# A change to a kernel

A Trainium2 kernel in Tile for eight cores. Each change is traced through the code before it is run; then its result is given, and at the end why.

## The inputs

From the reference program:

~~~python
D_MODEL = 2048
BATCH = 1
SEQ = 512
DEPTH = 1
GRID_W = 64
HEAD_DIM = 128
N_Q_HEADS = 8
N_KV_HEADS = 2
Q_PER_KV = N_Q_HEADS // N_KV_HEADS
ATTN_W = N_Q_HEADS * HEAD_DIM
KV_W = N_KV_HEADS * HEAD_DIM
ROPE_THETA = 10000.0
Q_BLOCK = 128
HYENA_W = D_MODEL - ATTN_W
HYENA_GROUPS = 8
HYENA_ORDER = 2
SHORT_TAPS = 3
FILTER_EMB = 33
FILTER_HIDDEN = 64
DECAY_TARGET = 1e-2
FAST_DECAY_PCT = 0.3
SLOW_DECAY_PCT = 1.5
IN_W = (HYENA_ORDER + 1) * HYENA_W + ATTN_W + 2 * KV_W + 2 * D_MODEL
D_FF = -(-8 * D_MODEL // (3 * 256)) * 256
EPS = 1e-6
kernel_name = "hybrid_hyena_gqa_gated_encoder"
_drawn_inputs = setup_float32
def setup_float32(seed: int = 0) -> dict:
    key = jax.random.key(0)
    ks = jax.random.split(key, 32)
    f32 = jnp.float32
    def dense(k, shape, fan_in):
        return jax.random.normal(k, (DEPTH,) + shape, f32) * (fan_in ** -0.5)
    def gain(k, n):
        return 1.0 + 0.05 * jax.random.normal(k, (DEPTH, n), f32)
    def small(k, shape):
        return 0.01 * jax.random.normal(k, (DEPTH,) + shape, f32)
    return {
        "x": jax.random.normal(ks[0], (BATCH, SEQ, D_MODEL), f32),
        "mix_norm_g": gain(ks[1], D_MODEL),
        "w_in": dense(ks[2], (D_MODEL, IN_W), D_MODEL),
        "b_gate": small(ks[3], (2 * D_MODEL,)),
        "hy_conv_w": dense(ks[4], (SHORT_TAPS, (HYENA_ORDER + 1) * HYENA_W), SHORT_TAPS),
        "hy_conv_b": small(ks[5], ((HYENA_ORDER + 1) * HYENA_W,)),
        "flt_w1": dense(ks[6], (FILTER_EMB, FILTER_HIDDEN), FILTER_EMB),
        "flt_b1": small(ks[7], (FILTER_HIDDEN,)),
        "flt_w2": dense(ks[8], (FILTER_HIDDEN, FILTER_HIDDEN), FILTER_HIDDEN),
        "flt_b2": small(ks[9], (FILTER_HIDDEN,)),
        "flt_w3": dense(ks[10], (FILTER_HIDDEN, FILTER_HIDDEN), FILTER_HIDDEN),
        "flt_b3": small(ks[11], (FILTER_HIDDEN,)),
        "flt_w4": dense(ks[12], (FILTER_HIDDEN, 2 * HYENA_W), FILTER_HIDDEN),
        "flt_freq": gain(ks[13], FILTER_HIDDEN),
        "hy_bias": jax.random.normal(ks[14], (DEPTH, HYENA_W), f32),
        "q_norm_g": gain(ks[15], HEAD_DIM),
        "k_norm_g": gain(ks[16], HEAD_DIM),
        "w_br_hyena": dense(ks[17], (HYENA_W, D_MODEL), HYENA_W),
        "w_br_attn": dense(ks[18], (ATTN_W, D_MODEL), ATTN_W),
        "w_out": dense(ks[19], (D_MODEL, D_MODEL), D_MODEL),
        "ffn_norm_g": gain(ks[20], D_MODEL),
        "w_ffn_gate": dense(ks[21], (D_MODEL, D_FF), D_MODEL),
        "w_ffn_up": dense(ks[22], (D_MODEL, D_FF), D_MODEL),
        "w_ffn_down": dense(ks[23], (D_FF, D_MODEL), D_FF),
    }
def setup_float32(seed=0):
    import zlib
    import numpy as np
    out = dict(_drawn_inputs(seed))
    spreads = {}
    factors = {'b_gate': 22.102,
     'hy_conv_b': 6.436,
     'flt_b1': 8.0,
     'flt_b2': 8.0,
     'flt_b3': 8.0,
     'flt_freq': 8.0,
     'q_norm_g': 8.0,
     'k_norm_g': 8.0}
    for name, (base, spread) in spreads.items():
        noise = np.random.default_rng([zlib.crc32(name.encode()), seed]).standard_normal(out[name].shape)
        drawn = base * np.exp(spread * noise) if base else spread * noise
        out[name] = __import__('jax').numpy.asarray(drawn.astype(out[name].dtype))
    for name, factor in factors.items():
        out[name] = (out[name] * factor).astype(out[name].dtype)
    return out
def setup_inputs():
    return {k: jnp.asarray(v).astype(jnp.bfloat16) for k, v in setup_float32(0).items()}
~~~

## The kernel

This version passes the check below. Parts that the changes do not touch are left out, as marked.

~~~python
import contextlib
import math
import numpy as np
import ml_dtypes
import concourse.bass as bass
from concourse import mybir
BF = mybir.dt.bfloat16
FH = mybir.dt.float16
F32 = mybir.dt.float32
ACT = mybir.ActivationFunctionType
OP = mybir.AluOpType
AX = mybir.AxisListType
ALL8 = ("core_a", "core_b", "hbm")
EPS = 1e-6
def input_shard_spec():
    return {
        "w_br_hyena": (None, None, ALL8),
        "w_br_attn": (None, None, ALL8),
        "w_out": (None, None, ALL8),
# ... lines 20 to 22 left out
        "ffn_norm_g": (None, ALL8),
        "hy_bias": (None, ALL8),
    }
def _tables():
    n = 512
    f = np.arange(n) + 0.5
    t = np.arange(n)
    w4 = 2 * np.pi * np.outer(t + 0.5, f) / 1024.0
    wk = 2 * np.pi * np.outer(t, f) / 1024.0
    def mat(a):
        return a.reshape(4, 128, n).transpose(1, 0, 2)
    dft = np.stack([mat(np.cos(w4)), mat(np.sin(w4)), mat(np.cos(wk)), mat(np.sin(wk))], axis=1)
    dft = np.ascontiguousarray(dft).astype(ml_dtypes.bfloat16)
    pos = np.arange(n, dtype=np.float64)
    tt = pos / (n - 1)
    fb = np.linspace(1e-4, 15, 16)
    ang = (2.0 * math.pi * pos / n)[:, None] * fb[None, :]
    z = np.concatenate([tt[:, None], np.cos(ang), -np.sin(ang)], axis=-1)
    zT = np.ascontiguousarray(z.T).astype(np.float32)
    maxd = math.log(1e-2) / 0.3
    mind = math.log(1e-2) / 1.5
    deltas = np.abs(np.linspace(mind, maxd, 1024))
    dec = np.exp(-tt[:, None] * deltas[None, :])
    decb = dec.copy()
    decb[0] = 0.0
    d2 = np.stack([dec, decb], axis=1)
    d2 = d2.reshape(4, 128, 2, 8, 128).transpose(3, 1, 0, 2, 4)
    d2 = np.ascontiguousarray(d2).astype(ml_dtypes.bfloat16)
    inv = 10000.0 ** (-np.arange(0, 64, 2) / 64.0)
    row = np.repeat(np.arange(8), 64)
    col = np.tile(np.arange(64), 8)
    ar = row[:, None] * inv[None]
    ac = col[:, None] * inv[None]
    C = np.concatenate([np.cos(ar), np.cos(ar), np.cos(ac), np.cos(ac)], -1)
    S = np.concatenate([-np.sin(ar), np.sin(ar), -np.sin(ac), np.sin(ac)], -1)
    rope = np.stack([C.reshape(4, 128, 128).transpose(1, 0, 2), S.reshape(4, 128, 128).transpose(1, 0, 2)], axis=1)
    tab = np.concatenate([np.eye(128), rope.reshape(128, -1)], axis=1)
    tab = np.ascontiguousarray(tab).astype(np.float16)
    return dft, zT, d2, tab
def kernel(tc, ins, outs):
    nc = tc.nc
    V, S, G, T = nc.vector, nc.scalar, nc.gpsimd, nc.tensor
    out = outs[0]
    pid = nc.partition_id()
    dft_np, zT_np, dec_np, tab_np = _tables()
# ... lines 68 to 73 stand in the diff
    GR = [list(range(8))]
    es = contextlib.ExitStack()
    with es:
        P = es.enter_context(tc.sbuf_pool(name="persist", bufs=1))
        psM = es.enter_context(tc.psum_pool(name="psM", bufs=4))
        psA = es.enter_context(tc.psum_pool(name="psA", bufs=4))
        xgE = [P.tile([128, 8, 2, 256], BF, name=f"xgE{h}") for h in range(2)]
        ssE = [P.tile([128, 8, 2], F32, name=f"ssE{h}") for h in range(2)]
        tab = P.tile([128, 1152], FH, name="tab")
        idh = tab[:, 0:128]
        rope = tab[:, 128:1152].rearrange("p (m t d) -> p m t d", m=2, t=4)
        idf = P.tile([128, 128], F32, name="idf")
        idb = P.tile([128, 128], BF, name="idb")
        ones_b = P.tile([128, 1], BF, name="ones_b")
        ones_f = P.tile([128, 128], F32, name="ones_f")
        xoT = P.tile([128, 2, 512], BF, name="xoT")
        bg = P.tile([128, 4], F32, name="bg")
        gf = P.tile([128, 2], F32, name="gf")
        cc = es.enter_context(contextlib.ExitStack())
        A = cc.enter_context(tc.sbuf_pool(name="phase1", bufs=1))
        hT = A.tile([128, 16, 512], FH, name="hT")
        wkv = A.tile([128, 16, 64], BF, name="wkv")
        sA = A.tile([128, 16, 256], BF, name="sA")
        sB = A.tile([128, 16, 256], BF, name="sB")
        wq = sB[:, :, 128:256]
        wh = [sB[:, :, 0:128], sA[:, :, 128:256], sA[:, :, 0:128]]
        wg = [A.tile([128, 16, 256], BF, name=f"wg{g}") for g in range(2)]
        dft = A.tile([128, 2, 4, 512], BF, name="dft")
        kvr = A.tile([128, 4, 64], FH, name="kvr")
        wbh = A.tile([128, 8, 256], BF, name="wbh")
        wba = A.tile([128, 8, 256], BF, name="wba")
        wo = A.tile([128, 16, 256], BF, name="wo")
        yhE = A.tile([128, 8, 512], BF, name="yhE")
        yaE = A.tile([128, 8, 512], BF, name="yaE")
        mE = [A.tile([128, 8, 2, 256], BF, name=f"mE{h}") for h in range(2)]
        thg = A.tile([128, 4, 512], BF, name="thg")
        yh = A.tile([128, 512], BF, name="yh")
# ... lines 111 to 118 stand in the diff
        colx = contextlib.ExitStack()
        col = colx.enter_context(
            tc.collective(
                replica_groups=GR,
                shared_outs=[h3E[:], kvE[:], yhE[:], yaE[:], mE[0][:], mE[1][:], xgE[0][:], xgE[1][:], ssE[0][:], ssE[1][:]],
                sems=11,
            )
        )
        def gather(c, dst, src, sem, pat="R p f -> S p R f", wait=True):
            inc = c.remote_dma_broadcast_einops(dst, src, remote_sem=sem, repeat=pat)
            if wait:
                c.wait_inc(sem, inc, acquire=[dst])
            return inc
# ... lines 132 to 214 stand in the diff
        cwb = A.tile([128, 3, 3], BF, name="cwb")
        cbb = A.tile([128, 3], BF, name="cbb")
# ... lines 217 to 317 stand in the diff
            V.tensor_tensor(t0[:], src[:], tab[:, 0], OP.mult)
            sv = src[:].rearrange("p t (a s d) -> p (t a) s d", a=2, s=2)
            tv = tab[:, 1].rearrange("p t (a s d) -> p (t a) s d", a=2, s=2)
            ov = t1[:].rearrange("p t (a s d) -> p (t a) s d", a=2, s=2)
            for s in range(2):
                V.tensor_tensor(ov[:, :, s], sv[:, :, 1 - s], tv[:, :, s], OP.mult)
            V.tensor_tensor(dst[:], t0[:], t1[:], OP.add)
        rq = W.tile([128, 4], F32, name="rq")
        V.tensor_scalar(rq[:], qsq[:], 1.0 / 128, EPS, OP.mult, OP.add)
        G.tensor_tensor(rq[:], rq[:], pw[:, 0:4], OP.pow)
        qr = W.tile([128, 4, 128], FH, name="qr")
        rope_apply(qs, rt[:, 0], qr, "q")
        V.tensor_scalar(rq[:], rq[:], 128.0**-0.5, None, OP.mult)
        g2 = V.snap((pid // 4) * 2) if hasattr(V, "snap") else (pid // 4) * 2
        ko = W.tile([128, 4, 128], FH, name="ko")
        vo = W.tile([128, 4, 128], FH, name="vo")
        V.tensor_copy(ko[:].rearrange("p t (r d) -> p r t d", r=2), kvE[:, bass.ds(g2, 2)])
        V.tensor_copy(vo[:].rearrange("p t (r d) -> p r t d", r=2), kvE[:, bass.ds(g2 + 4, 2)])
        ksq = W.tile([128, 4], F32, name="ksq")
        for t4 in range(4):
            S.activation(jq[:], ko[:, t4], ACT.Square, accum_out=ksq[:, t4 : t4 + 1])
        V.tensor_scalar(ksq[:], ksq[:], 1.0 / 128, EPS, OP.mult, OP.add)
        G.tensor_tensor(ksq[:], ksq[:], pw[:, 0:4], OP.pow)
        kn = ko
        for t4 in range(4):
            V.tensor_scalar(kn[:, t4], ko[:, t4], ksq[:, t4 : t4 + 1], None, OP.mult)
        kro = W.tile([128, 4, 128], FH, name="kro")
        rope_apply(kn, rt[:, 1], kro, "k")
        qT = W.tile([128, 512], FH, name="qT")
        kT = W.tile([128, 512], FH, name="kT")
        for src, dst, eng in ((qr, qT, S), (kro, kT, V)):
            pt = psA.tile([128, 4, 128], FH, name="ptq", tag="aux")
            for t4 in range(4):
                T.transpose(pt[:, t4], src[:, t4], idh)
            if eng is S:
# ... lines 353 to 408 stand in the diff
        for m in range(2):
            pU = psA.tile([128, 4, 128], F32, name="pU", tag="aux")
            for fc in range(4):
                for t4 in range(4):
                    T.matmul(pU[:, fc], dft[:, m, t4, fc * 128 : (fc + 1) * 128], zt[:, t4], start=t4 == 0, stop=t4 == 3)
            if m == 0:
                S.copy(U[:, m], pU[:])
            else:
                V.tensor_copy(U[:, m], pU[:])
        t0 = dkv[:, 4]
        t1 = dkv[:, 5]
        t2 = dkv[:, 6]
        t3 = dkv[:, 7]
        V.tensor_tensor(t0, U[:, 0], Kf[:, 0], OP.mult)
        V.tensor_tensor(t1, U[:, 1], Kf[:, 1], OP.mult)
        V.tensor_tensor(Yf[:, 0], t0, t1, OP.add)
        V.tensor_tensor(t2, U[:, 1], Kf[:, 0], OP.mult)
        V.tensor_tensor(t3, U[:, 0], Kf[:, 1], OP.mult)
        V.tensor_tensor(Yf[:, 1], t2, t3, OP.subtract)
        pC = psA.tile([128, 512], F32, name="pC", tag="aux")
        for m in range(2):
            for fc in range(4):
                T.matmul(pC[:], Yf[:, m, fc], dft[:, m, fc], start=(m == 0 and fc == 0), stop=(m == 1 and fc == 3))
        bz = W.tile([128, 512], F32, name="ac")
        V.tensor_scalar(bz[:], z[:], hb[:], None, OP.mult)
# ... lines 434 to 446 stand in the diff
            for c in range(2):
                pa = psM.tile([128, 256], F32, name="pa", tag="mm")
                for k in range(8):
                    T.matmul(pa[:], wba[:, k, c * 128 : (c + 1) * 128], yaE[:, k, ts_], start=k == 0, stop=k == 7)
# ... lines 451 to 459 stand in the diff
        R2 = [P.tile([128, 256], F32, name=f"R2{h}") for h in range(2)]
        for hf in range(2):
            ts_ = slice(hf * 256, hf * 256 + 256)
            xg = P.tile([128, 2, 256], BF, name=f"xg{hf}")
            sqs = []
            pss = psA.tile([128, 2], F32, name="pss", tag="aux")
            for c in range(2):
                po = psM.tile([128, 256], F32, name="po", tag="mm")
                for k in range(16):
                    T.matmul(po[:], wo[:, k, c * 128 : (c + 1) * 128], mE[hf][:, k // 2, k % 2], start=k == 0, stop=k == 15)
                x1 = P.tile([128, 256], F32, name=f"x1{c}")
                V.scalar_tensor_tensor(x1[:], po[:], 0.5, xoT[:, c, ts_], OP.mult, OP.add)
                S.activation(xg[:, c], x1[:], ACT.Copy, scale=gf[:, c : c + 1])
                sq = P.tile([128, 256], BF, name=f"sq{c}")
                S.activation(sq[:], x1[:], ACT.Square)
                sqs.append(sq)
                V.tensor_copy(x1h[:, c, ts_], x1[:])
                V.tensor_tensor(x1l[:, c, ts_], x1[:], x1h[:, c, ts_], OP.subtract)
            for b in range(2):
                for c in range(2):
                    T.matmul(
                        pss[:, b : b + 1], sqs[c][:, b * 128 : b * 128 + 128], ones_b[:], start=c == 0, stop=c == 1
# ... lines 482 to 484 left out
            i1 = gather(col, xgE[hf][:], xg[:], col.sems[5 + hf], "R p c f -> S p R c f", wait=False)
            i2 = gather(col, ssE[hf][:], sso[:], col.sems[5 + hf], "R p f -> S p R f", wait=False)
            col.wait_inc(col.sems[5 + hf], i1 + i2, acquire=[xgE[hf][:], ssE[hf][:]])
        colx.close()
        B = es.enter_context(tc.sbuf_pool(name="phase2", bufs=1, reuse_waits="tile"))
        wd = B.tile([128, 44, 256], BF, name="wd")
        gt = A.tile([128, 16, 512], BF, name="hT")
        gw = [A.tile([128, 16, 256], BF, name="sA"), A.tile([128, 16, 256], BF, name="wg0"), gt[:, :, 0:256]]
        uw = [A.tile([128, 16, 256], BF, name="sB"), A.tile([128, 16, 256], BF, name="wg1"), gt[:, :, 256:384]]
        hid = [
            [A.tile([128, 8, 2, 256], BF, name=n) for n in ("yhE", "yaE")],
            [A.tile([128, 8, 2, 256], BF, name=n) for n in ("mE0", "mE1")],
        ]
        hid[0].append(A.tile([128, 8, 1, 256], BF, name="wbh"))
        hid[1].append(A.tile([128, 8, 1, 256], BF, name="wba"))
        hmx = [B.tile([128, 9, 256], BF, name=f"hmx{h}") for h in range(2)]
        oE = [A.tile([128, 2, 8, 256], BF, name=n) for n in ("dft", "wo")]
        wgv = ins["w_ffn_gate"][0].rearrange("(k p) c -> p k c", p=128)
        wuv = ins["w_ffn_up"][0].rearrange("(k p) c -> p k c", p=128)
# ... lines 504 to 509 left out
        wdv = ins["w_ffn_down"][0].rearrange("(r q) c -> r q c", r=8)
        for r in range(8):
            nc.sync.dma_start(wd[:, r * 5 : r * 5 + 5], wdv[r, 0:640].rearrange("(c p) n -> p c n", p=128))
        for s in range(2):
            nc.sync.dma_start(
                wd[s * 64 : s * 64 + 64, 40:44],
                ins["w_ffn_down"][0].rearrange("(j s q) c -> s q j c", j=4, s=2)[s, 640:704],
            )
        c2 = es.enter_context(
            tc.collective(
                replica_groups=GR,
                shared_outs=[t[:] for t in hid[0] + hid[1] + hmx + oE],
                sems=11,
            )
        )
        def norm_scale(hf):
            rs = B.tile([128, 4], F32, name=f"rs{hf}")
# ... lines 527 to 533 stand in the diff
                T.matmul(pR[:, b], ones_f[:], dg[:, b], start=True, stop=True)
            V.tensor_copy(R2[hf][:], pR[:].rearrange("p b t -> p (b t)"))
        def proj(w, lo, hf):
            p = psM.tile([128, 256], F32, name="pf2", tag="mm")
            for k in range(16):
                T.matmul(p[:], w[:, k, lo : lo + 128], xgE[hf][:, k // 2, k % 2], start=k == 0, stop=k == 15)
            return p
        ho = [A.tile([128, 8, 256], BF, name=n) for n in ("kvE", "thg")]
        def pair(c, hf):
            p = proj(gw[c // 2], (c % 2) * 128, hf)
            t = B.tile([128, 256], F32, name=f"ft{c % 2}")
            V.tensor_tensor(t[:], p[:], R2[hf][:], OP.mult)
            s = B.tile([128, 256], F32, name=f"fs{c % 2}")
            S.activation(s[:], t[:], ACT.Silu)
            p = proj(uw[c // 2], (c % 2) * 128, hf)
            u = B.tile([128, 256], F32, name=f"fu{c % 2}")
            V.tensor_tensor(u[:], p[:], R2[hf][:], OP.mult)
# ... lines 551 to 565 stand in the diff
                if j == 0 and hf == 1:
                    norm_scale(1)
                sem = c2.sems[3 * hf + j]
                pair(2 * j, hf)
                if j < 2:
                    pair(2 * j + 1, hf)
                    gather(c2, hid[hf][j][:], ho[hf][:, 2 * j : 2 * j + 2], sem, "R p c f -> S p R c f")
                else:
                    mixed(hf)
                    i1 = gather(c2, hid[hf][2][:], ho[hf][:, 4:5], sem, "R p c f -> S p R c f", wait=False)
                    i2 = gather(c2, hmx[hf][0:64, 1:9], ho[hf][0:64, 5], sem, "R p f -> S p R f", wait=False)
                    i3 = gather(c2, hmx[hf][64:128, 0:8], ho[hf][64:128, 5], sem, "R p f -> S p R f", wait=False)
                    c2.wait_inc(sem, i1 + i2 + i3, acquire=[hid[hf][2][:], hmx[hf][:]])
        def down(hf, b, lo, n, oo):
            tl = slice(b * 128, b * 128 + 128)
            tg = slice(hf * 256 + b * 128, hf * 256 + b * 128 + 128)
            p = psM.tile([128, n], F32, name="pd", tag="mm")
            cs = slice(lo, lo + n)
            first = True
            for c in range(5):
                for r in range(8):
                    T.matmul(p[:], hid[hf][c // 2][:, r, c % 2, tl], wd[:, r * 5 + c, cs], start=first, stop=False)
                    first = False
            for j in range(4):
                T.matmul(p[:], hmx[hf][:, 2 * j + 1, tl], wd[:, 40 + j, cs], start=False, stop=False)
            for c in range(n // 128):
                for q, src in enumerate((x1h, x1l)):
                    T.matmul(
                        p[:, c * 128 : c * 128 + 128],
                        src[:, lo // 128 + c, tg],
                        idb[:],
# ... lines 597 to 600 left out
        for hf in range(2):
            for b in range(2):
                oo = B.tile([128, 256], BF, name=f"oo{b}")
                ns = 2 if hf == 1 and b == 1 else 1
                w = 256 // ns
                dst = oE[hf][:, b]
                for q in range(ns):
                    down(hf, b, q * w, w, oo)
                    gather(
                        c2,
                        dst[:, :, q * w : q * w + w],
                        oo[:, q * w : q * w + w],
                        c2.sems[6 + hf * 2 + b + q],
                        "R p c -> S p R c",
                    )
                t0 = hf * 256 + b * 128
                nc.sync.dma_start(out[0, t0 : t0 + 128, :].rearrange("p (r c) -> p r c", r=8), dst)
~~~

## The check

Each version is built for the chip and then run in the instruction-level simulator with its race detector on. The run must end, and the outputs must be finite and agree with the reference within bounds. A version can fail by a data race, a semaphore race, a deadlock, NaN or inf, wrong values, a read of memory that it has not written, or a refusal by the build. The simulator fills memory that was never written with NaN and refuses most reads of bytes that still belong to an earlier tile. Tile gives a tile its slot at its first write; tiles of one tag take their slots in the order in which the code first writes them, while other ready work may be reordered; a deadlock over slots is found when the kernel is built. The race detector takes semaphore waits and drains, with what follows from them, as order. Queue order serves between TensorE's matmuls and transposes, except in the row-tile case below; on another engine it does not order a compute instruction's write after an earlier compute instruction's read, whatever the distance. It also counts as data races, when nothing orders them, two engines on one PSUM bank and 32-partition quadrant, reads included; two matmuls from different row tiles of one tiling mode into one bank and quadrant; and two Pool instructions in which different Q7 cores both read or both write the same 16 partitions, the cores being counted from each operand's start partition. A wait on an engine's compute instruction covers its earlier compute instructions. Most reads of SBUF or PSUM bytes last written under another tensor's name are refused, padding included.

## Change 1, to the kernel above

~~~diff
--- before.py
+++ after.py
@@ -68,6 +68,7 @@
     dft_d = nc.inline_tensor(dft_np, name="dft_tab")
     zT_d = nc.inline_tensor(zT_np, name="z_tab")
     dec_d = nc.inline_tensor(dec_np, name="dec_tab")
+    id_b = nc.inline_tensor(np.eye(128).astype(ml_dtypes.bfloat16), name="id_b")
     tab_d = nc.inline_tensor(tab_np, name="half_tab")
     x = ins["x"][0]
     w_in = ins["w_in"][0]
@@ -111,8 +112,6 @@
         ya = A.tile([128, 512], BF, name="ya")
         qs = A.tile([128, 4, 128], FH, name="qs")
         qsq = A.tile([128, 4], F32, name="qsq")
-        m0 = A.tile([128, 256], F32, name="m0")
-        m1 = A.tile([128, 256], F32, name="m1")
         mo = [A.tile([128, 2, 256], BF, name=f"mo{h}") for h in range(2)]
         kvE = A.tile([128, 8, 4, 64], FH, name="kvE")
         h3E = A.tile([64, 8, 64], BF, name="h3E")
@@ -132,83 +131,19 @@
         St = tc.sbuf_pool(name="stage", bufs=1)
         St_ = St.__enter__()
         xs = [St_.tile([128, 2048], BF, name=f"xs{i}") for i in range(4)]
-        xn = [St_.tile([128, 2048], FH, name=f"xn{i}") for i in range(4)]
+        sqj = St_.tile([128, 2048], BF, name="sqj")
         def wcols(lo, n):
             return w_in[:, bass.ds(lo, n)].rearrange("(k p) c -> p k c", p=128)
+        ET = mybir.EngineType
+        early = tc.manual_schedule(engines={ET.SP, ET.Pool, ET.Activation, ET.DVE})
+        early.__enter__()
         pw = P.tile([128, 4], F32, name="pw")
         gx = A.tile([128, 16], BF, name="gx")
-        S.dma_start(gx[:], ins["mix_norm_g"][0].rearrange("(k p) -> p k", p=128))
-        S.dma_start(tab[:], tab_d[:, :])
         zT = A.tile([33, 64], F32, name="zT")
-        S.dma_start(zT[:], zT_d[:, bass.ds(pid * 64, 64)])
         w1b = A.tile([33, 64], BF, name="w1b")
         w23b = A.tile([64, 2, 64], BF, name="w23b")
         w4b = A.tile([64, 2, 128], BF, name="w4b")
         fv = A.tile([64, 4], BF, name="fv")
-        S.dma_start(w1b[:], ins["flt_w1"][0])
-        nc.sync.dma_start(xs[0][:], x[0:128, :])
-        nc.sync.dma_start(wkv[:], wcols(4096 + pid * 64, 64))
-        nc.sync.dma_start(xs[1][:], x[128:256, :])
-        nc.sync.dma_start(xs[2][:], x[256:384, :])
-        nc.sync.dma_start(xs[3][:], x[384:512, :])
-        nc.sync.dma_start(wq, wcols(3072 + pid * 128, 128))
-        for g in (2, 1):
-            nc.sync.dma_start(wh[g], wcols(g * 1024 + pid * 128, 128))
-        nc.sync.dma_start(dft[:], dft_d[:, 0:2])
-        nc.sync.dma_start(wh[0], wcols(pid * 128, 128))
-        for j, nm in enumerate(["flt_b1", "flt_b2", "flt_b3", "flt_freq"]):
-            G.dma_start(fv[:, j : j + 1], ins[nm][0].rearrange("(p o) -> p o", o=1))
-        G.dma_start(w23b[:, 0], ins["flt_w2"][0])
-        G.dma_start(w23b[:, 1], ins["flt_w3"][0])
-        G.memset(pw[:], -0.5)
-        def late_loads():
-            G.dma_start(w4b[:], ins["flt_w4"][0].rearrange("k (j c) -> k j c", j=2)[:, :, bass.ds(pid * 128, 128)])
-            G.dma_start(gqk[:, 0], ins["q_norm_g"][0:1, :].to_broadcast([128, 128]))
-            G.dma_start(gqk[:, 1], ins["k_norm_g"][0:1, :].to_broadcast([128, 128]))
-            for g in range(3):
-                G.dma_start(cwb[:, g], ins["hy_conv_w"][0][:, bass.ds(g * 1024 + pid * 128, 128)].rearrange("j c -> c j"))
-                G.dma_start(cbb[:, g : g + 1], ins["hy_conv_b"][0:1, bass.ds(g * 1024 + pid * 128, 128)].rearrange("o c -> c o"))
-            G.dma_start(hbb[:], ins["hy_bias"].rearrange("o c -> c o"))
-            for g in range(2):
-                G.dma_start(
-                    bgb[:, 2 * g : 2 * g + 2],
-                    ins["b_gate"][0:1, bass.ds(g * 2048 + pid * 256, 256)].rearrange("o (c p) -> p (o c)", p=128),
-                )
-            G.dma_start(gfb[:], ins["ffn_norm_g"].rearrange("o (c p) -> p (o c)", p=128))
-            G.tensor_copy(cw[:], cwb[:])
-            G.tensor_copy(cb[:], cbb[:])
-            G.tensor_copy(hb[:], hbb[:])
-            G.tensor_copy(gf[:], gfb[:])
-            G.tensor_scalar(bg[:], bgb[:], 0.5, None, OP.mult)
-            for i in range(2):
-                gv = gqk[:, i].rearrange("p (a s d) -> p a s d", a=2, s=2)
-                pv = gsw[:, i].rearrange("p (a s d) -> p a s d", a=2, s=2)
-                for q in range(2):
-                    V.tensor_copy(pv[:, :, q], gv[:, :, 1 - q])
-                V.tensor_tensor(rt[:, i, 0], rope[:, 0], gqk[:, i].unsqueeze(1).to_broadcast([128, 4, 128]), OP.mult)
-                V.tensor_tensor(rt[:, i, 1], rope[:, 1], gsw[:, i].unsqueeze(1).to_broadcast([128, 4, 128]), OP.mult)
-        def filter_mlp():
-            w1 = A.tile([33, 64], F32, name="w1")
-            w23 = A.tile([64, 2, 64], F32, name="w23")
-            fvf = A.tile([64, 4], F32, name="fvf")
-            fsc = A.tile([64, 1], F32, name="fsc")
-            V.tensor_copy(w1[:], w1b[:])
-            V.tensor_copy(w23[:], w23b[:])
-            V.tensor_copy(fvf[:], fv[:])
-            V.tensor_scalar(fsc[:], fvf[:, 3:4], 1.0 / (2.0 * math.pi), None, OP.mult)
-            h = zT
-            MAG = 12582912.0
-            for l in range(3):
-                pf = psA.tile([64, 64], F32, name="pf", tag="aux")
-                T.matmul(pf[:], w1[:] if l == 0 else w23[:, l - 1], h[:], start=True, stop=True)
-                v = A.tile([64, 64], F32, name=f"fv{l}")
-                n = A.tile([64, 64], F32, name=f"fn{l}")
-                V.tensor_scalar(v[:], pf[:], fvf[:, l : l + 1], fsc[:], OP.add, OP.mult)
-                V.tensor_scalar(n[:], v[:], MAG, -MAG, OP.add, OP.add)
-                V.tensor_tensor(v[:], v[:], n[:], OP.subtract)
-                h = A.tile([64, 64], BF if l == 2 else F32, name=f"fh{l}")
-                S.activation(h[:], v[:], ACT.Sin, scale=6.283185)
-            gather(col, h3E[:], h[:], col.sems[7])
         gqk = A.tile([128, 2, 128], BF, name="gqk")
         gsw = A.tile([128, 2, 128], BF, name="gsw")
         rt = A.tile([128, 2, 2, 4, 128], FH, name="rt")
@@ -217,101 +152,160 @@
         hbb = A.tile([128, 1], BF, name="hbb")
         bgb = A.tile([128, 4], BF, name="bgb")
         gfb = A.tile([128, 2], BF, name="gfb")
+        for i in range(4):
+            nc.sync.dma_start(xs[i][:], x[i * 128 : i * 128 + 128, :])
+        nc.sync.dma_start(wq, wcols(3072 + pid * 128, 128))
+        for g in (2, 1):
+            nc.sync.dma_start(wh[g], wcols(g * 1024 + pid * 128, 128))
+        nc.sync.dma_start(wkv[:], wcols(4096 + pid * 64, 64))
+        nc.sync.dma_start(dft[:], dft_d[:, 0:2])
+        nc.sync.dma_start(wh[0], wcols(pid * 128, 128))
+        S.dma_start(idb[:], id_b[:, :])
+        S.dma_start(gx[:], ins["mix_norm_g"][0].rearrange("(k p) -> p k", p=128))
+        S.dma_start(zT[:], zT_d[:, bass.ds(pid * 64, 64)])
+        S.dma_start(w1b[:], ins["flt_w1"][0])
+        for j, nm in enumerate(["flt_b1", "flt_b2", "flt_b3", "flt_freq"]):
+            G.dma_start(fv[:, j : j + 1], ins[nm][0].rearrange("(p o) -> p o", o=1))
+        G.dma_start(w23b[:, 0], ins["flt_w2"][0])
+        G.dma_start(w23b[:, 1], ins["flt_w3"][0])
+        G.memset(pw[:], -0.5)
+        G.memset(ones_b[:], 1.0)
+        G.memset(ones_f[:], 1.0)
+        G.dma_start(
+            cwb[:],
+            ins["hy_conv_w"][0].rearrange("j (g c) -> j g c", g=3)[:, :, bass.ds(pid * 128, 128)].rearrange("j g c -> c g j"),
+        )
+        G.dma_start(
+            cbb[:], ins["hy_conv_b"][0].rearrange("(g c) -> g c", g=3)[:, bass.ds(pid * 128, 128)].rearrange("g c -> c g")
+        )
         cw = A.tile([128, 3, 3], F32, name="cw")
         cb = A.tile([128, 3], F32, name="cb")
         hb = A.tile([128, 1], F32, name="hb")
         gxf = A.tile([128, 16], F32, name="gxf")
+        w1 = A.tile([33, 64], F32, name="w1")
+        w23 = A.tile([64, 2, 64], F32, name="w23")
+        fvf = A.tile([64, 4], F32, name="fvf")
+        fsc = A.tile([64, 1], F32, name="fsc")
+        st = A.tile([128, 4], F32, name="st")
+        r1 = A.tile([128, 4], F32, name="r1")
+        jq = A.tile([128, 128], BF, name="jq")
+        Rb = A.tile([128, 512], F32, name="Rb")
         V.tensor_copy(gxf[:], gx[:])
-        st = A.tile([128, 4, 4], F32, name="st")
-        jq = A.tile([128, 128], BF, name="jq")
+        MAG = 12582912.0
+        mlp_h = [zT]
+        def mlp(l):
+            pf = psA.tile([64, 64], F32, name="pf", tag="aux")
+            T.matmul(pf[:], w1[:] if l == 0 else w23[:, l - 1], mlp_h[0][:], start=True, stop=True)
+            v = A.tile([64, 64], F32, name=f"fv{l}")
+            n = A.tile([64, 64], F32, name=f"fn{l}")
+            V.tensor_scalar(v[:], pf[:], fvf[:, l : l + 1], fsc[:], OP.add, OP.mult)
+            V.tensor_scalar(n[:], v[:], MAG, -MAG, OP.add, OP.add)
+            V.tensor_tensor(v[:], v[:], n[:], OP.subtract)
+            h = A.tile([64, 64], BF if l == 2 else F32, name=f"fh{l}")
+            S.activation(h[:], v[:], ACT.Sin, scale=6.283185)
+            mlp_h[0] = h
         for tt in range(4):
+            S.activation(sqj[:], xs[tt][:], ACT.Square, accum_out=st[:, tt : tt + 1])
+            if tt > 0:
+                mlp(tt - 1)
+            for kg in range(2):
+                pt = psA.tile([128, 8, 128], BF, name="pt", tag="aux")
+                for k in range(8):
+                    T.transpose(pt[:, k], xs[tt][:, (kg * 8 + k) * 128 : (kg * 8 + k + 1) * 128], idb[:])
+                dst = hT[:, kg * 8 : kg * 8 + 8, tt * 128 : (tt + 1) * 128]
+                V.tensor_tensor(dst, pt[:], gxf[:, kg * 8 : kg * 8 + 8].unsqueeze(2).to_broadcast([128, 8, 128]), OP.mult)
             if tt == 0:
-                S.activation(xn[tt][:, 0:1024], xs[tt][:, 0:1024], ACT.Square, accum_out=st[:, tt, 0:1])
-                V.scalar_tensor_tensor(
-                    xn[tt][:, 1024:2048], xs[tt][:, 1024:2048], 1.0, xs[tt][:, 1024:2048], OP.mult, OP.mult, accum_out=st[:, tt, 1:2]
-                )
-                V.tensor_tensor(st[:, tt, 2:3], st[:, tt, 0:1], st[:, tt, 1:2], OP.add)
-            else:
-                S.activation(xn[tt][:], xs[tt][:], ACT.Square, accum_out=st[:, tt, 2:3])
-            V.tensor_scalar(st[:, tt, 2:3], st[:, tt, 2:3], 1.0 / 2048, EPS, OP.mult, OP.add)
-            G.tensor_tensor(st[:, tt, 3:4], st[:, tt, 2:3], pw[:, 0:1], OP.pow)
-            V.tensor_scalar(xn[tt][:], xs[tt][:], st[:, tt, 3:4], None, OP.mult)
-            for kg in range(4):
-                pt = psA.tile([128, 4, 128], FH, name="pt", tag="aux")
-                for k in range(4):
-                    T.transpose(pt[:, k], xn[tt][:, (kg * 4 + k) * 128 : (kg * 4 + k + 1) * 128], idh)
-                dst = hT[:, kg * 4 : kg * 4 + 4, tt * 128 : (tt + 1) * 128]
-                if kg < 3:
-                    V.tensor_tensor(
-                        dst, pt[:], gxf[:, kg * 4 : kg * 4 + 4].unsqueeze(2).to_broadcast([128, 4, 128]), OP.mult
-                    )
-                else:
-                    for k in range(4):
-                        S.activation(dst[:, k], pt[:, k], ACT.Copy, scale=gxf[:, kg * 4 + k : kg * 4 + k + 1])
-            pkv = psM.tile([128, 64], F32, name="pkv", tag="mm")
-            for k in range(16):
-                T.matmul(pkv[:], hT[:, k, tt * 128 : (tt + 1) * 128], wkv[:, k], start=k == 0, stop=k == 15)
-            S.copy(kvr[:, tt], pkv[:])
+                V.tensor_copy(w1[:], w1b[:])
+                V.tensor_copy(w23[:], w23b[:])
+                V.tensor_copy(fvf[:], fv[:])
+                V.tensor_scalar(fsc[:], fvf[:, 3:4], 1.0 / (2.0 * math.pi), None, OP.mult)
+                V.tensor_copy(idf[:], idb[:])
+                V.tensor_copy(idh, idb[:])
+        V.tensor_scalar(st[:], st[:], 1.0 / 2048, EPS, OP.mult, OP.add)
+        G.tensor_tensor(r1[:], st[:], pw[:], OP.pow)
+        gather(col, h3E[:], mlp_h[0][:], col.sems[7])
+        G.dma_start(hbb[:], ins["hy_bias"].rearrange("o c -> c o"))
+        G.dma_start(w4b[:], ins["flt_w4"][0].rearrange("k (j c) -> k j c", j=2)[:, :, bass.ds(pid * 128, 128)])
+        G.dma_start(gqk[:, 0], ins["q_norm_g"][0:1, :].to_broadcast([128, 128]))
+        G.dma_start(gqk[:, 1], ins["k_norm_g"][0:1, :].to_broadcast([128, 128]))
+        G.tensor_copy(cw[:], cwb[:])
+        G.tensor_copy(cb[:], cbb[:])
+        for g in range(2):
+            G.dma_start(
+                bgb[:, 2 * g : 2 * g + 2],
+                ins["b_gate"][0:1, bass.ds(g * 2048 + pid * 256, 256)].rearrange("o (c p) -> p (o c)", p=128),
+            )
+        G.dma_start(gfb[:], ins["ffn_norm_g"].rearrange("o (c p) -> p (o c)", p=128))
+        S.dma_start(tab[:], tab_d[:, :])
+        dg4 = A.tile([128, 4, 128], F32, name="m01")
+        pRb = psA.tile([128, 4, 128], F32, name="pRb", tag="aux")
+        for tt in range(4):
+            V.tensor_scalar(dg4[:, tt], idf[:], r1[:, tt : tt + 1], None, OP.mult)
+            T.matmul(pRb[:, tt], ones_f[:], dg4[:, tt], start=True, stop=True)
+        S.copy(Rb[:], pRb[:].rearrange("p a b -> p (a b)"))
+        for tt in range(4):
             pq = psM.tile([128, 128], F32, name="pq", tag="mm")
             for k in range(16):
                 T.matmul(pq[:], hT[:, k, tt * 128 : (tt + 1) * 128], wq[:, k], start=k == 0, stop=k == 15)
-            V.tensor_copy(qs[:, tt], pq[:])
-            S.activation(jq[:], pq[:], ACT.Square, accum_out=qsq[:, tt : tt + 1])
-            if tt == 0:
-                V.tensor_copy(idb[:], idh)
-                V.tensor_copy(idf[:], idh)
-                G.memset(ones_b[:], 1.0)
-                G.memset(ones_f[:], 1.0)
-            if tt == 1:
-                filter_mlp()
-        gather(col, kvE[:], kvr[:], col.sems[0], "R p t d -> S p R t d")
-        late_loads()
+            V.tensor_scalar(qs[:, tt], pq[:], r1[:, tt : tt + 1], None, OP.mult)
+            S.activation(jq[:], pq[:], ACT.Square, scale=r1[:, tt : tt + 1], accum_out=qsq[:, tt : tt + 1])
+        early.__exit__(None, None, None)
         St.__exit__(None, None, None)
         Wp = tc.sbuf_pool(name="work", bufs=1, reuse_waits="tile")
         W = Wp.__enter__()
         dec = W.tile([128, 4, 2, 128], BF, name="dec")
         dk = W.tile([128, 2, 4, 512], BF, name="dk")
         xo = W.tile([128, 8, 256], BF, name="pr")[:, 0:4]
-        nc.sync.dma_start(dk[:], dft_d[:, 2:4])
-        nc.sync.dma_start(dec[:], dec_d[bass.ds(pid, 1)].rearrange("o p a b c -> (o p) a b c"))
-        for g in range(2):
-            nc.sync.dma_start(wg[g][:], wcols(4608 + g * 2048 + pid * 256, 256))
-        nc.sync.dma_start(xo, x[:, bass.ds(pid * 256, 256)].rearrange("(t p) c -> p t c", p=128))
-        nc.sync.dma_start(wbh[:], ins["w_br_hyena"][0].rearrange("(k p) c -> p k c", p=128))
-        nc.sync.dma_start(wba[:], ins["w_br_attn"][0].rearrange("(k p) c -> p k c", p=128))
-        nc.sync.dma_start(wo[:], ins["w_out"][0].rearrange("(k p) c -> p k c", p=128))
-        for c in range(2):
-            px = psA.tile([128, 4, 128], BF, name="px", tag="aux")
-            for t4 in range(4):
-                T.transpose(px[:, t4], xo[:, t4, c * 128 : (c + 1) * 128], idb[:])
-            V.tensor_copy(xoT[:, c], px[:].rearrange("p a b -> p (a b)"))
-        h3 = h3E[:].rearrange("p r t -> p (r t)")
-        kr = W.tile([128, 4, 2, 128], BF, name="f0")
-        ka = W.tile([128, 4, 2, 128], BF, name="f1")
+        with tc.manual_schedule(engines={ET.SP}):
+            nc.sync.dma_start(dec[:], dec_d[bass.ds(pid, 1)].rearrange("o p a b c -> (o p) a b c"))
+            nc.sync.dma_start(dk[:], dft_d[:, 2:4])
+            for g in range(2):
+                nc.sync.dma_start(wg[g][:], wcols(4608 + g * 2048 + pid * 256, 256))
+            nc.sync.dma_start(xo, x[:, bass.ds(pid * 256, 256)].rearrange("(t p) c -> p t c", p=128))
+            nc.sync.dma_start(wba[:], ins["w_br_attn"][0].rearrange("(k p) c -> p k c", p=128))
+            nc.sync.dma_start(wbh[:], ins["w_br_hyena"][0].rearrange("(k p) c -> p k c", p=128))
+            nc.sync.dma_start(wo[:], ins["w_out"][0].rearrange("(k p) c -> p k c", p=128))
+        uc = {}
+        def hyena_proj(g):
+            ph = psM.tile([128, 512], F32, name="ph", tag="mm")
+            for k in range(16):
+                T.matmul(ph[:], wh[g][:, k], hT[:, k], start=k == 0, stop=k == 15)
+            up = W.tile([128, 514], FH, name="up")
+            G.memset(up[:, 0:1], 0.0)
+            G.memset(up[:, 513:514], 0.0)
+            V.tensor_tensor(up[:, 1:513], ph[:], Rb[:], OP.mult)
+            ac = W.tile([128, 512], F32, name="ac")
+            S.activation(ac[:], up[:, 1:513], ACT.Identity, bias=cb[:, g : g + 1], scale=cw[:, g, 1:2])
+            V.scalar_tensor_tensor(ac[:], up[:, 0:512], cw[:, g, 0:1], ac[:], OP.mult, OP.add)
+            u = W.tile([128, 512], BF, name=f"u{g}")
+            V.scalar_tensor_tensor(u[:], up[:, 2:514], cw[:, g, 2:3], ac[:], OP.mult, OP.add)
+            uc[g] = u
+        hyena_proj(2)
+        hyena_proj(1)
+        for tt in range(4):
+            pkv = psM.tile([128, 64], F32, name="pkv", tag="mm")
+            for k in range(16):
+                T.matmul(pkv[:], hT[:, k, tt * 128 : (tt + 1) * 128], wkv[:, k], start=k == 0, stop=k == 15)
+            S.activation(kvr[:, tt], pkv[:], ACT.Copy, scale=r1[:, tt : tt + 1])
+        gather(col, kvE[:], kvr[:], col.sems[0], "R p t d -> S p R t d")
+        z = W.tile([128, 512], BF, name="z")
+        V.tensor_tensor(z[:], uc[2][:], uc[1][:], OP.mult)
+        zt = W.tile([128, 4, 128], BF, name="zt")
+        pz = psA.tile([128, 4, 128], BF, name="pz", tag="aux")
         for t4 in range(4):
-            pk = psA.tile([128, 256], F32, name="pk", tag="aux")
-            T.matmul(pk[:], h3[:, t4 * 128 : (t4 + 1) * 128], w4b[:].rearrange("p a b -> p (a b)"), start=True, stop=True)
-            V.tensor_tensor(kr[:, t4].rearrange("p a b -> p (a b)"), pk[:], dec[:, t4].rearrange("p a b -> p (a b)"), OP.mult)
-        S.activation(ka[:], kr[:], ACT.Abs)
-        ed = W.tile([128, 2, 4, 128], BF, name="f2")
-        V.tensor_tensor(ed[:, 0], kr[:, :, 0], kr[:, :, 1], OP.add)
-        V.tensor_tensor(ed[:, 1], kr[:, :, 1], kr[:, :, 0], OP.subtract)
-        pn = psA.tile([128, 1], F32, name="pn", tag="aux")
-        for t4 in range(4):
-            for a in range(2):
-                T.matmul(pn[:], ka[:, t4, a], ones_b[:], start=(t4 == 0 and a == 0), stop=(t4 == 3 and a == 1))
-        invn = W.tile([128, 1], F32, name="invn")
-        V.tensor_scalar(invn[:], pn[:], 512.0, None, OP.mult)
-        V.reciprocal(invn[:], invn[:])
-        Kf = W.tile([128, 2, 4, 128], BF, name="Kf")
-        for m in range(2):
-            pK = psA.tile([128, 4, 128], F32, name="pK", tag="aux")
-            for fc in range(4):
-                for t4 in range(4):
-                    T.matmul(
-                        pK[:, fc], dk[:, m, t4, fc * 128 : (fc + 1) * 128], ed[:, m, t4], start=t4 == 0, stop=t4 == 3
-                    )
-            S.copy(Kf[:, m], pK[:])
+            T.transpose(pz[:, t4], z[:, t4 * 128 : (t4 + 1) * 128], idb[:])
+        S.copy(zt[:], pz[:])
+        for i in range(2):
+            gv = gqk[:, i].rearrange("p (a s d) -> p a s d", a=2, s=2)
+            pv = gsw[:, i].rearrange("p (a s d) -> p a s d", a=2, s=2)
+            for q in range(2):
+                V.tensor_copy(pv[:, :, q], gv[:, :, 1 - q])
+            V.tensor_tensor(rt[:, i, 0], rope[:, 0], gqk[:, i].unsqueeze(1).to_broadcast([128, 4, 128]), OP.mult)
+            V.tensor_tensor(rt[:, i, 1], rope[:, 1], gsw[:, i].unsqueeze(1).to_broadcast([128, 4, 128]), OP.mult)
+        G.tensor_copy(hb[:], hbb[:])
+        G.tensor_copy(gf[:], gfb[:])
+        G.tensor_scalar(bg[:], bgb[:], 0.5, None, OP.mult)
+        hyena_proj(0)
         def rope_apply(src, tab, dst, nm):
             t0 = W.tile([128, 4, 128], FH, name="rp0")
             t1 = W.tile([128, 4, 128], FH, name="rp1")
@@ -353,56 +347,33 @@
                 S.copy(dst[:], pt[:].rearrange("p a b -> p (a b)"))
             else:
                 V.tensor_copy(dst[:], pt[:].rearrange("p a b -> p (a b)"))
-        mx = W.tile([128, 4], F32, name="mx")
-        sm = W.tile([128, 4], F32, name="sm")
-        ri = W.tile([128, 4], F32, name="ri")
-        pr = W.tile([128, 4, 512], FH, name="pr")
-        pnm = pr
+        h3 = h3E[:].rearrange("p r t -> p (r t)")
+        kr = W.tile([128, 4, 2, 128], BF, name="f0")
+        ka = W.tile([128, 8, 2, 128], BF, name="pT")[:, 0:4]
         for t4 in range(4):
-            pS = psA.tile([128, 512], F32, name="pS", tag="aux")
-            T.matmul(pS[:], qT[:, t4 * 128 : (t4 + 1) * 128], kT[:], start=True, stop=True)
-            c1 = slice(t4, t4 + 1)
-            V.tensor_reduce(mx[:, c1], pS[:], AX.X, OP.max, negate=True)
-            V.tensor_tensor(mx[:, c1], mx[:, c1], rq[:, c1], OP.mult)
-            S.activation(pr[:, t4], pS[:], ACT.Exp, bias=mx[:, c1], scale=rq[:, c1], accum_out=sm[:, c1])
-            V.reciprocal(ri[:, c1], sm[:, c1])
-            V.tensor_scalar(pnm[:, t4], pr[:, t4], ri[:, c1], None, OP.mult)
-        pT = W.tile([128, 4, 512], FH, name="pT")
-        for kc in range(4):
-            pp = psA.tile([128, 512], FH, name="pp", tag="aux")
-            for t4 in range(4):
-                T.transpose(pp[:, t4 * 128 : (t4 + 1) * 128], pnm[:, t4, kc * 128 : (kc + 1) * 128], idh)
-            if kc % 2 == 0:
-                S.copy(pT[:, kc], pp[:])
-            else:
-                V.tensor_copy(pT[:, kc], pp[:])
-        pY = psA.tile([128, 512], F32, name="pY", tag="aux")
-        for kc in range(4):
-            T.matmul(pY[:], vo[:, kc], pT[:, kc], start=kc == 0, stop=kc == 3)
-        S.copy(ya[:], pY[:])
-        gather(col, yaE[:], ya[:], col.sems[1])
-        uc = {}
-        for g in (2, 1, 0):
-            ph = psM.tile([128, 512], F32, name="ph", tag="mm")
-            for k in range(16):
-                T.matmul(ph[:], wh[g][:, k], hT[:, k], start=k == 0, stop=k == 15)
-            up = W.tile([128, 514], FH, name="up")
-            G.memset(up[:, 0:1], 0.0)
-            G.memset(up[:, 513:514], 0.0)
-            ac = W.tile([128, 512], F32, name="ac")
-            S.activation(ac[:], ph[:], ACT.Identity, bias=cb[:, g : g + 1], scale=cw[:, g, 1:2])
-            S.copy(up[:, 1:513], ph[:])
-            V.scalar_tensor_tensor(ac[:], up[:, 0:512], cw[:, g, 0:1], ac[:], OP.mult, OP.add)
-            u = W.tile([128, 512], BF, name=f"u{g}")
-            V.scalar_tensor_tensor(u[:], up[:, 2:514], cw[:, g, 2:3], ac[:], OP.mult, OP.add)
-            uc[g] = u
-        z = W.tile([128, 512], BF, name="z")
-        V.tensor_tensor(z[:], uc[2][:], uc[1][:], OP.mult)
-        zt = W.tile([128, 4, 128], BF, name="zt")
-        pz = psA.tile([128, 4, 128], BF, name="pz", tag="aux")
+            pk = psA.tile([128, 256], F32, name="pk", tag="aux")
+            T.matmul(pk[:], h3[:, t4 * 128 : (t4 + 1) * 128], w4b[:].rearrange("p a b -> p (a b)"), start=True, stop=True)
+            V.tensor_tensor(kr[:, t4].rearrange("p a b -> p (a b)"), pk[:], dec[:, t4].rearrange("p a b -> p (a b)"), OP.mult)
+        S.activation(ka, kr[:], ACT.Abs)
+        ed = W.tile([128, 2, 4, 128], BF, name="f2")
+        V.tensor_tensor(ed[:, 0], kr[:, :, 0], kr[:, :, 1], OP.add)
+        V.tensor_tensor(ed[:, 1], kr[:, :, 1], kr[:, :, 0], OP.subtract)
+        pn = psA.tile([128, 1], F32, name="pn", tag="aux")
         for t4 in range(4):
-            T.transpose(pz[:, t4], z[:, t4 * 128 : (t4 + 1) * 128], idb[:])
-        S.copy(zt[:], pz[:])
+            for a in range(2):
+                T.matmul(pn[:], ka[:, t4, a], ones_b[:], start=(t4 == 0 and a == 0), stop=(t4 == 3 and a == 1))
+        invn = W.tile([128, 1], F32, name="invn")
+        V.tensor_scalar(invn[:], pn[:], 512.0, None, OP.mult)
+        V.reciprocal(invn[:], invn[:])
+        Kf = W.tile([128, 2, 4, 128], BF, name="Kf")
+        for m in range(2):
+            pK = psA.tile([128, 4, 128], F32, name="pK", tag="aux")
+            for fc in range(4):
+                for t4 in range(4):
+                    T.matmul(
+                        pK[:, fc], dk[:, m, t4, fc * 128 : (fc + 1) * 128], ed[:, m, t4], start=t4 == 0, stop=t4 == 3
+                    )
+            S.copy(Kf[:, m], pK[:])
         dkv = W.tile([128, 8, 4, 128], BF, name="dk")
         U = dkv[:, 0:2]
         Yf = dkv[:, 2:4]
@@ -434,13 +405,48 @@
         V.scalar_tensor_tensor(bz[:], pC[:], invn[:], bz[:], OP.mult, OP.add)
         V.tensor_tensor(yh[:], bz[:], uc[0][:], OP.mult)
         gather(col, yhE[:], yh[:], col.sems[2])
+        mx = W.tile([128, 4], F32, name="mx")
+        sm = W.tile([128, 4], F32, name="sm")
+        ri = W.tile([128, 4], F32, name="ri")
+        pr = W.tile([128, 4, 512], FH, name="pr")
+        pnm = pr
+        for t4 in range(4):
+            pS = psA.tile([128, 512], F32, name="pS", tag="aux")
+            T.matmul(pS[:], qT[:, t4 * 128 : (t4 + 1) * 128], kT[:], start=True, stop=True)
+            c1 = slice(t4, t4 + 1)
+            V.tensor_reduce(mx[:, c1], pS[:], AX.X, OP.max, negate=True)
+            V.tensor_tensor(mx[:, c1], mx[:, c1], rq[:, c1], OP.mult)
+            S.activation(pr[:, t4], pS[:], ACT.Exp, bias=mx[:, c1], scale=rq[:, c1], accum_out=sm[:, c1])
+            V.reciprocal(ri[:, c1], sm[:, c1])
+            V.tensor_scalar(pnm[:, t4], pr[:, t4], ri[:, c1], None, OP.mult)
+        pT = W.tile([128, 4, 512], FH, name="pT")
+        for kc in range(4):
+            pp = psA.tile([128, 512], FH, name="pp", tag="aux")
+            for t4 in range(4):
+                T.transpose(pp[:, t4 * 128 : (t4 + 1) * 128], pnm[:, t4, kc * 128 : (kc + 1) * 128], idh)
+            if kc % 2 == 0:
+                S.copy(pT[:, kc], pp[:])
+            else:
+                V.tensor_copy(pT[:, kc], pp[:])
+        pY = psA.tile([128, 512], F32, name="pY", tag="aux")
+        for kc in range(4):
+            T.matmul(pY[:], vo[:, kc], pT[:, kc], start=kc == 0, stop=kc == 3)
+        S.copy(ya[:], pY[:])
+        gather(col, yaE[:], ya[:], col.sems[1])
+        for c in range(2):
+            px = psA.tile([128, 4, 128], BF, name="px", tag="aux")
+            for t4 in range(4):
+                T.transpose(px[:, t4], xo[:, t4, c * 128 : (c + 1) * 128], idb[:])
+            V.tensor_copy(xoT[:, c], px[:].rearrange("p a b -> p (a b)"))
         for g in range(2):
             for c in range(2):
                 pg = psM.tile([128, 512], F32, name="pg", tag="mm")
                 for k in range(16):
                     T.matmul(pg[:], wg[g][:, k, c * 128 : (c + 1) * 128], hT[:, k], start=k == 0, stop=k == 15)
                 j = 2 * g + c
-                S.activation(thg[:, j], pg[:], ACT.Tanh, bias=bg[:, j : j + 1], scale=0.5)
+                tg = W.tile([128, 512], F32, name="ac" if c == 0 else "f0")
+                V.tensor_tensor(tg[:], pg[:], Rb[:], OP.mult)
+                S.activation(thg[:, j], tg[:], ACT.Tanh, bias=bg[:, j : j + 1], scale=0.5)
         Wp.__exit__(None, None, None)
         for hf in range(2):
             ts_ = slice(hf * 256, hf * 256 + 256)
@@ -451,9 +457,11 @@
                 pb = psM.tile([128, 256], F32, name="pb", tag="mm")
                 for k in range(8):
                     T.matmul(pb[:], wbh[:, k, c * 128 : (c + 1) * 128], yhE[:, k, ts_], start=k == 0, stop=k == 7)
-                V.scalar_tensor_tensor(m0[:], thg[:, 2 + c, ts_], 1.0, pa[:], OP.add, OP.mult)
-                V.scalar_tensor_tensor(m1[:], thg[:, c, ts_], 1.0, pb[:], OP.add, OP.mult)
-                V.tensor_tensor(mo[hf][:, c], m0[:], m1[:], OP.add)
+                m01 = A.tile([128, 2, 256], F32, name="m01")
+                m0, m1 = m01[:, 0], m01[:, 1]
+                V.scalar_tensor_tensor(m0, thg[:, 2 + c, ts_], 1.0, pa[:], OP.add, OP.mult)
+                V.scalar_tensor_tensor(m1, thg[:, c, ts_], 1.0, pb[:], OP.add, OP.mult)
+                V.tensor_tensor(mo[hf][:, c], m0, m1, OP.add)
             gather(col, mE[hf][:], mo[hf][:], col.sems[3 + hf], "R p c f -> S p R c f")
         x1h = P.tile([128, 2, 512], BF, name="x1h")
         x1l = P.tile([128, 2, 512], BF, name="x1l")
@@ -527,7 +535,7 @@
             V.tensor_reduce(rs[:, 0:2], ssE[hf][:].rearrange("p r t -> p t r"), AX.X, OP.add)
             V.tensor_scalar(rs[:, 0:2], rs[:, 0:2], 1.0 / 2048, EPS, OP.mult, OP.add)
             G.tensor_tensor(rs[:, 2:4], rs[:, 0:2], pw[:, 0:2], OP.pow)
-            dg = B.tile([128, 2, 128], F32, name="dg")
+            dg = A.tile([128, 4, 128], F32, name="m01")
             pR = psA.tile([128, 2, 128], F32, name="pR", tag="aux")
             for b in range(2):
                 V.tensor_scalar(dg[:, b], idf[:], rs[:, 2 + b : 3 + b], None, OP.mult)
@@ -551,15 +559,16 @@
             V.tensor_tensor(ho[hf][:, c], u[:], s[:], OP.mult)
         def mixed(hf):
             p = proj(gw[2], 128, hf)
-            t = B.tile([64, 256], F32, name="ftm")
-            V.tensor_tensor(t[:], p[0:64], R2[hf][0:64], OP.mult)
-            s = B.tile([128, 256], F32, name="fsm")
-            S.activation(s[0:64], t[:], ACT.Silu)
-            S.activation(s[64:128], t[:], ACT.Silu)
-            u = B.tile([128, 256], F32, name="fum")
+            mx4 = A.tile([128, 4, 256], F32, name="rt")
+            t = mx4[0:64, 0]
+            V.tensor_tensor(t, p[0:64], R2[hf][0:64], OP.mult)
+            s = mx4[:, 1]
+            S.activation(s[0:64], t, ACT.Silu)
+            S.activation(s[64:128], t, ACT.Silu)
+            u = mx4[:, 2]
             V.tensor_tensor(u[64:128], p[64:128], R2[hf][64:128], OP.mult)
             V.tensor_tensor(u[0:64], p[64:128], R2[hf][64:128], OP.mult)
-            V.tensor_tensor(ho[hf][:, 5], u[:], s[:], OP.mult)
+            V.tensor_tensor(ho[hf][:, 5], u, s, OP.mult)
         norm_scale(0)
         for j in range(3):
             for hf in range(2):
~~~

### Trace

1. Hunks in order.
   - An inline bf16 identity, `id_b`.
   - Tiles `m0`/`m1` go.
   - `xn` goes, `sqj` comes, and a `manual_schedule` over SP, Pool, Activation and DVE opens.
   - The early section is rewritten: tiles `r1`, `Rb`, `st` [128,4], and `dg4` under name "m01"; psA tag "aux" carries `pt` (now [128,8,128] BF), `pf`, `pRb`; sems 7 and 0.
   - Stage and work sections: `hyena_proj`, `kvr`, `z`/`zt`, `rt` move; the `px` block leaves its place after the loads.
   - The filter block moves after `qT`/`kT`, with `ka` under name "pT" and "f1" gone.
   - Attention moves behind the `yh` gather, and `px` behind attention.
   - `tg` under "ac"/"f0".
   - `m01` views, `dg` in A, `mx4` under "rt".

2. Does the deferred normalisation keep the values? `hT` now holds x times gain, without the row factor. `qs` takes `r1[:, tt]` with tokens on partitions, and `kvr` takes it through `scale=r1[:, tt : tt + 1]`. For `ph` and `pg` tokens run along the free dimension, so `Rb` must hold r1[t] in every partition. `ones_f` times the diagonal `dg4[:, tt]` gives exactly that, and `Rb` multiplies into `up[:, 1:513]` and `tg`. The sum of squares scales too, since `qsq` squares with scale r1. Values agree.

3. Early PSUM. `pt` is 8·128·2 = 2048 bytes, one bank. `pRb` is 4·128·4 = 2048 bytes, one bank, with four separate single-matmul groups on disjoint columns. The PSUM page says a `first_mm` clears bits rather than data, and none of these groups continues after another starts, so nothing is lost.

4. Can the early order jam? At tt=0 `aux` gets two `pt`. DVE does the two products, then copies `w1`, `w23`, `fvf`, computes `fsc`, and makes `idf` and `idh`. At tt=1 ACT squares, then `mlp(0)` writes `pf`, DVE runs three operations and ACT the Sin. DVE next takes the two `pt` products, which need only transposes of `xs[1]`. At tt=3 `mlp(2)` reads the `h` of `mlp(1)`, made a trip before. Pool computes `r1` from `st` after DVE's scalar step and before the gather on sem 7. Each wait points backwards in the code.

5. `tab`: `V.tensor_copy(idh, idb[:])` writes columns 0 to 127, then `S.dma_start(tab[:], tab_d[:, :])` writes all 1152. Both accesses are to the one tile, so the write-after-write is tracked. `rope` is read only after the DMA. `idb` has a writer, `S.dma_start(idb[:], id_b[:, :])`, before its first transpose. `ones_b`, `ones_f` and `pw` are set by Pool before use.

6. The `cwb` DMA has shape [128,3,3] on both sides, source steps 1, 1024, 3072. It is scattered by element but reaches its partitions through dim 0. `cbb` has [128,3] on both sides. No printed rule refuses either.

7. Shared names in A and phase 2. "m01" is 2048 bytes in all three uses. "rt" is 2·2·4·128·2 = 4096 bytes, and `mx4` is 4·256·4 = 4096. `mixed` writes `s` and `u` on both halves before the product reads them. A gains `Rb`, 2048 bytes, while W loses "f1", 2048, and B loses `dg` and three work tiles. Space does not press.

8. Shared names in W, each with one slot (`bufs=1`).
   - "dk": `dk` is last read by the `pK` matmuls, and `dkv` is first written after them in code. This closes.
   - "pT": `ka` is last read by the `pn` matmuls, which precede `pT`. This closes.
   - "ac" and "f0": `bz` and `kr` are finished before `tg`.

   That leaves "pr".

9. "pr" has two tenants. The first is `xo = W.tile([128, 8, 256], BF, name="pr")[:, 0:4]`, written by an SP DMA early in the work phase. The second is `pr = W.tile([128, 4, 512], FH, name="pr")`, first written by `S.activation(pr[:, t4], pS[:], ACT.Exp, ...)`. Which accesses read `xo`? Only `T.transpose(px[:, t4], xo[:, t4, c * 128 : (c + 1) * 128], idb[:])`, two trips of four. Those used to follow the loads, ahead of attention. After the diff they stand after `gather(col, yaE[:], ya[:], col.sems[1])`, behind all of attention.

10. A release waits for every accessor of its tile, so the slot of `xo` comes free only after the eight `px` transposes. The first Exp, at t4=0, cannot have the slot before then.

11. Could the scheduler hoist the `px` transposes over the Exp? TensorE is not among the engines under manual order here, and `xo` and `idb` are ready early. But `px` is a psA tile with `tag="aux"`, and tiles of one tag are first written in code order. The order from attention on is `pS` four times, `pp` four times, `pY`, then `px` twice. So the first `px` write comes after the first write of `pp` and `pY`.

12. Can `pp` be written without `pr`? No: `T.transpose(pp[...], pnm[:, t4, ...], idh)` reads `pnm = pr`, and `pnm[:, t4]` is produced from the Exp result. `pY` needs `pT`, which comes from `pp`. The ring is: Exp into `pr` waits for the slot of `xo`; that waits for the `px` transposes; `px` waits for its turn behind `pp`; `pp` waits for `pr`. The number of free banks does not matter, since the turn itself is behind `pp`.

13. Does anything break the ring? `xo` has no copy, and the slice `[:, 0:4]` keeps the whole tile's slot. `px` uses neither tag "mm" nor another pool. The work pool is opened with `bufs=1, reuse_waits="tile"`, which gives one slot per name; no printed line adds another. The ring stands.

14. Remaining places: the later `px` copies to `xoT` would still precede its use in `x1`, and `hT` keeps its name until phase 2, so neither adds a fault. Lines left out in the middle do not touch this ring.

15. Weighing: the arithmetic, PSUM groups, new operands and name sharing close. The slot of "pr" makes a cycle that holds on every schedule, and it would be met while slots are being assigned, before anything runs. The forecast is a deadlock over slots, found by the build.

Verdict before the run: it deadlocks (chance of passing: 4 in 100).

### Result

The version deadlocked.

~~~text
concourse.bass_interp.DeadlockException: Deadlock detected!
Tile pr_799 (needed by I-804, InstActivation from kernel.py::419) is waiting for a slot of tag 'pr' (without tag= or offset=, a tile's tag is its name) of pool 'work' (bufs=1); all of that tag's slots are held by pr_440.
If the tiles on a line above must be live at the same time, raise bufs= for their tag or give some of them another tag.
Core 0, ins I-805, InstReciprocal from kernel.py::420 deadlocked waiting for instruction I-804, InstActivation from kernel.py::419 to complete in instruction I-805
Core 0, ins I-806, InstTensorScalarPtr from kernel.py::421 deadlocked waiting for instruction I-804, InstActivation from kernel.py::419 to complete in instruction I-806
Core 0, ins I-806, InstTensorScalarPtr from kernel.py::421 deadlocked waiting for instruction I-805, InstReciprocal from kernel.py::420 to complete in instruction I-806
Core 0, ins I-812, InstReciprocal from kernel.py::420 deadlocked waiting for instruction I-811, InstActivation from kernel.py::419 to complete in instruction I-812
Core 0, ins I-813, InstTensorScalarPtr from kernel.py::421 deadlocked waiting for instruction I-811, InstActivation from kernel.py::419 to complete in instruction I-813
Core 0, ins I-813, InstTensorScalarPtr from kernel.py::421 deadlocked waiting for instruction I-812, InstReciprocal from kernel.py::420 to complete in instruction I-813
Core 0, ins I-826, InstReciprocal from kernels/tile_own_066e30937c7
~~~

## Trying a fix

Steps 9 to 12 already found this fault. The holder `pr_440` is the tile behind `xo`; the waiting `pr_799` is the attention tile `pr`, whose first Exp is I-804, at `kernel.py::419`. The repair places both `px` trips ahead of attention, leaving both tiles their shared slot.

~~~diff
--- before.py
+++ after.py
@@ -406,4 +406,9 @@
         V.tensor_tensor(yh[:], bz[:], uc[0][:], OP.mult)
         gather(col, yhE[:], yh[:], col.sems[2])
+        for c in range(2):
+            px = psA.tile([128, 4, 128], BF, name="px", tag="aux")
+            for t4 in range(4):
+                T.transpose(px[:, t4], xo[:, t4, c * 128 : (c + 1) * 128], idb[:])
+            V.tensor_copy(xoT[:, c], px[:].rearrange("p a b -> p (a b)"))
         mx = W.tile([128, 4], F32, name="mx")
         sm = W.tile([128, 4], F32, name="sm")
@@ -434,9 +439,4 @@
         S.copy(ya[:], pY[:])
         gather(col, yaE[:], ya[:], col.sems[1])
-        for c in range(2):
-            px = psA.tile([128, 4, 128], BF, name="px", tag="aux")
-            for t4 in range(4):
-                T.transpose(px[:, t4], xo[:, t4, c * 128 : (c + 1) * 128], idb[:])
-            V.tensor_copy(xoT[:, c], px[:].rearrange("p a b -> p (a b)"))
         for g in range(2):
             for c in range(2):
~~~

With `px` written after `pC` and before the first `pS`, the eight transposes need only `xo`, `idb` and banks whose readers come earlier in the code, so slot "pr" comes free before the first Exp. No bytes are added. The shared names "dk", "pT", "ac", "f0", "m01" and "rt" have earlier tenants whose last reads precede the next writes. The remaining risk is a second fault behind the stalled build, such as a race in the later, never reached parts. Chance of passing: 85 in 100.

The patched version was refused by the build.

~~~text
ValueError: Unable to balance aps with more than 3 dims for APs cwb_172 and hy_conv_w with shapes [128, 9, 1, 1] and [128, 3, 3, 1]; aps [[9, 128], [1, 9], [1, 1], [1, 1]] and [[1, 128], [1024, 3], [3072, 3], [1, 1]]
Generated at kernel.py:174
ant_traceback:   File "test.py", line 546, in test_kernel
_ret = kernel(tc, ins, outs)
File "kernel.py", line 174, in kernel
G.dma_start(
I-200:  PL DMACopy out=[sym_ap(cwb_172), R64[Pool_bcreg0_lo:Pool_bcreg0_hi]] in=[sym_ap(hy_conv_w), R64[Pool_bcreg0_lo:Pool_bcreg0_hi]] queue=qPoolDynamic mode=Copy oob_is_err=True cce_op=AluOpType.bypass single_packet=False ant_dge_precooked=False  update:S[DMASW6_88]+=16 layer=timed_kernel
~~~

### A second try, on top of the first

The first try's cause held: no wait on slot "pr" is left, and another fault, hidden until then, now shows. The message, at `kernel.py:174`, names the DMA into `cwb_172`. Its rearrange gives the source partition step 1 by 128, then g step 1024 by 3, then j step 3072 by 3. With g outside j these two do not merge, and as the last step is not 1, an element dim [1, 1] is added: four dims, where three are allowed. The destination's nine elements merge, which does not help. Change 1 folded three DMAs into this one; step 6 let it through. The repair must drop one dim: a DMA per g has 128 by 3 and the element dim. The `cbb` DMA has only partition, g and element dims, so it stays.

~~~diff
--- before.py
+++ after.py
@@ -172,8 +172,6 @@
         G.memset(ones_b[:], 1.0)
         G.memset(ones_f[:], 1.0)
-        G.dma_start(
-            cwb[:],
-            ins["hy_conv_w"][0].rearrange("j (g c) -> j g c", g=3)[:, :, bass.ds(pid * 128, 128)].rearrange("j g c -> c g j"),
-        )
+        for g in range(3):
+            G.dma_start(cwb[:, g], ins["hy_conv_w"][0][:, bass.ds(g * 1024 + pid * 128, 128)].rearrange("j c -> c j"))
         G.dma_start(
             cbb[:], ins["hy_conv_b"][0].rearrange("(g c) -> g c", g=3)[:, bass.ds(pid * 128, 128)].rearrange("g c -> c g")
~~~

Each source is now [1, 128], [3072, 3] and the element dim, three in all, in the form that the passing kernel used, and the three writes fill all nine columns of `cwb` before `cw` is copied. `cbb` has the same number of dims, [1, 128], [1024, 3] and one more, so it should balance. Two more DMAs join the Pool queue, with no new wait cycle. The simulated run has not been reached yet, so a race or a wrong value may still show. Chance of passing: 80 in 100.

The patched version passed the check.

The pass confirms both repairs together: the first try's run had already got past the slot wait, and this one past the `cwb` load, with no race or wrong value behind them; the patched version was not run on a chip. The patch cures both faults. It gives up the place of `px` behind attention and the single folded `cwb` load. `cbb` stays folded and needs no mending.

## Why change 1 failed

Two rules decide. Tiles of one name, without `tag=`, `offset=` or a `bufs=` of their own, in a `bufs=1` pool share a slot, which comes free only after every accessor of its tenant. Tiles of one tag are first written in code order, as the check states. Before the change, the `px` loop stood right after the loads, so `xo` was finished before attention wrote `pr`.

The second fault is the load of `cwb`, which the slot cycle hid. The build has to balance the two access patterns of a DMA within three dims, as its refusal shows. Dims merge only where the outer step equals the inner step times the inner count. The source has g outside j, with steps 1024 and 3072, so they stay apart, and the partition and element dims make four. The kernel before the change loaded each g by itself, which left one tap dim per DMA and three dims in all.

On a chip. The build stops while the instructions are being ordered, so no program exists and nothing reaches a chip.

The trace in hindsight. The forecast was right, by the real cause. Step 9 decided it: it asked who reads `xo` and found the `px` transposes "behind all of attention"; steps 11 and 12 closed the ring through "aux" and `pnm = pr`. The first message confirms the slot, the holder and the waiting Exp, and the part shown prints nothing of "aux".

Step 8 is sound: each earlier tenant of "dk", "pT", "ac" and "f0" is finished, in code order, before the next one is first written. Step 6 erred on the `cwb` load. It closed it with "No printed rule refuses either", which is only the absence of a rule, and step 15 then counted the new operands as closed. The first try's run refused that load as soon as the slot cycle was gone. Step 6 had the steps 1, 1024 and 3072 at hand; it did not ask whether they merge, nor count the dims. `cbb`, with one dim fewer, passed as written. Step 1 lists sem 0 with the early section, but after the change `gather(col, kvE[:], kvr[:], col.sems[0], ...)` stands in the work section, and only the gather on sem 7 is left in the early one; neither fault turns on this. The slot cycle did not depend on this, so the verdict stands, but mending it alone did not make a version that passes.

To carry over. When a change moves a tile's last reader later, check whether a later tile of the same name in a `bufs=1` pool is first written before that reader, and whether the reader's own PSUM tag places it behind that writer's dependents. When a change folds several DMAs into one, count the dims that are left after merging, with the element dim that is added where the last step is more than 1.
